# Conditioned transformer block with attention, state-space branch and gated feed-forward

A Trainium2 kernel in Tile, and a series of changes to it. Each change is traced through the code, then its result is given.

The kernel streams weight blocks of 256 by 512 from HBM into five "raw" slots, following the list `plan`, and `go` walks that list in order. Each block of kind "w" is split into a rounded F32R part `hi` on ScalarE and a remainder `lo` on VectorE, and TensorE adds the products hi·hi, hi·lo and lo·hi into "mm" PSUM tiles, of which there are two. The results are consumed by post functions that `later` files in `agenda` under a step number, while generators for the setup, the state-space scan and attention are advanced between steps by `run_bg` or finished by `drain`. Large activations share seven "e8" slots, short-lived ones share two "w4" slots, and the pools "ssm", "late" and "ffn" are opened in turn. Tile derives every semaphore from the reads and writes of the tiles, so the written order and the slot counts decide what can run.

## The inputs

The reference program's inputs, by name, type and shape:

~~~text
x: float32 [1, 256, 2048]
c: float32 [1, 2048]
positions: int32 [1, 256]
w_mod: float32 [1, 2048, 12288]
b_mod: float32 [1, 12288]
norm1_g: float32 [1, 2048]
w_in: float32 [1, 2048, 8192]
q_norm_g: float32 [1, 128]
k_norm_g: float32 [1, 128]
ssm_lambda_re: float32 [1, 64, 64]
ssm_lambda_im: float32 [1, 64, 64]
ssm_log_dt: float32 [1, 64]
ssm_b_re: float32 [1, 64, 64, 16]
ssm_b_im: float32 [1, 64, 64, 16]
ssm_c_re: float32 [1, 64, 16, 64]
ssm_c_im: float32 [1, 64, 16, 64]
ssm_d: float32 [1, 1024]
w_glu: float32 [1, 1024, 1024]
b_glu: float32 [1, 1024]
w_attn_br: float32 [1, 1024, 2048]
w_ssm_br: float32 [1, 1024, 2048]
w_out: float32 [1, 2048, 2048]
norm2_g: float32 [1, 2048]
w_up: float32 [1, 2048, 11264]
conv_w: float32 [1, 3, 11264]
conv_b: float32 [1, 11264]
w_down: float32 [1, 5632, 2048]
~~~

## The kernel

This version passes the check below. Parts that the changes do not touch are left out, as marked.

~~~python
import math
from contextlib import ExitStack
import numpy as np
import concourse.bass as bass
import concourse.tile as tile
from concourse import mybir
from concourse._compat import with_exitstack
F32 = mybir.dt.float32
F32R = mybir.dt.float32r
I32 = mybir.dt.int32
AF = mybir.ActivationFunctionType
ALU = mybir.AluOpType
AX = mybir.AxisListType
PSUM = bass.MemoryType.PSUM
D = 2048
S = 256
H = 8
DH = 128
HID = 5632
EPS = 1e-6
NEG = -1e30
RND = 12582912.0
def _parts(value, bits, n):
    out = []
    for i in range(n - 1):
        e = math.floor(math.log2(abs(value))) + 1
        q = 2.0 ** (e - bits)
        p = math.floor(value / q) * q
        out.append(p)
        value -= p
    out.append(float(np.float32(value)))
    return out
def constants():
    ident = np.eye(128, dtype=np.float32)
    tri = np.where(np.arange(128)[None, :] <= np.arange(128)[:, None], 0.0, NEG).astype(np.float32)
    mask = np.concatenate([tri, np.zeros((128, 128), np.float32), tri], axis=1)
    par = ((np.arange(128)[:, None] // 64) == ((np.arange(128)[None, :] // 16) % 2)).astype(np.float32)
    half = DH // 2
    inv = (10000.0 ** (-np.arange(half) / half)).astype(np.float32)
    return np.ascontiguousarray(np.concatenate(
        [ident, mask, par, par.T, np.broadcast_to(inv, (128, half))], axis=1))
class Count:
    def __init__(self, engine, price):
        self._engine, self._price, self.time = engine, price, 0.0
    def __getattr__(self, name):
        f = getattr(self._engine, name)
        def call(out, *a, **k):
            self.time += self._price(name, out, a, k)
            return f(out, *a, **k)
        return call
def _free(ap):
    n = 1
    for d in ap.shape[1:]:
        n *= d
    return n
def _dve_price(name, out, a, k):
    src = a[0] if a and hasattr(a[0], "shape") else out
    n = max(_free(out), _free(src))
    fast = name in ("tensor_scalar", "tensor_copy", "memset")
    return 0.065 + n / (1700.0 if fast else 950.0)
def _pe_price(name, out, a, k):
    rhs = a[1]
    n = _free(rhs)
    if name == "transpose":
        return 0.11
    if rhs.dtype == F32R:
        return 0.002 + n * 0.000418
    cols = out.shape[0]
    return (0.002 + n * 0.00167) / (4 if cols == 32 else 1) + 0.01
@with_exitstack
def block_kernel(ctx: ExitStack, tc: tile.TileContext, I, out):
    nc = tc.nc
    V, PE = Count(nc.vector, _dve_price), Count(nc.tensor, _pe_price)
    A, DMA = nc.scalar, nc.sync
    const = ctx.enter_context(tc.tile_pool(name="const", bufs=1))
    wp = ctx.enter_context(tc.tile_pool(name="wp", bufs=1))
    act = ctx.enter_context(tc.tile_pool(name="act", bufs=1))
    sm = ctx.enter_context(tc.tile_pool(name="sm", bufs=2))
    ps = ctx.enter_context(tc.tile_pool(name="ps", bufs=1, space=PSUM))
    def mm_tile(shape, name):
        return ps.tile(shape, F32, name=name, tag="mm", bufs=2)
    def bu_tile(shape, name):
        return ps.tile(shape, F32, name=name, tag="bu", bufs=1)
    def py_tile(shape, name):
        return ps.tile(shape, F32, name=name, tag="py", bufs=1)
    def m1_tile(shape, name):
        return ps.tile(shape, F32, name=name, tag="m1", bufs=1)
    def e8(name, dt=F32, shape=(128, 8, 256)):
        return act.tile(list(shape), dt, name=name, tag="e8", bufs=7)
    def w4(name, shape, dt=F32):
        return sm.tile(list(shape), dt, name=name, tag="w4", bufs=2)
    def wsrc(w, kb, c0):
        return w.rearrange("(k p) n -> p k n", p=128)[:, 2 * kb:2 * kb + 2, c0:c0 + 512]
    RAW = 5
    plan = []
    loaded = []
    place = {"load": 0}
    def load_next():
        kind, src, _ = plan[place["load"]]
        raw = wp.tile([128, 2, 512], F32, name="raw", tag="raw", bufs=RAW)
        DMA.dma_start(raw, src)
        loaded.append(raw)
        place["load"] += 1
    def load_until(i):
        while place["load"] <= i and place["load"] < len(plan):
            load_next()
    bg = []
    agenda = {}
    clock = {"step": 0}
    def later(n, fn):
        agenda.setdefault(clock["step"] + n, []).append(fn)
    def run_bg(force=False):
        V.time = max(V.time, PE.time - 3.0)
        for g in list(bg):
            while V.time < PE.time:
                try:
                    next(g)
                except StopIteration:
                    bg.remove(g)
                    break
    def drain(g):
        for _ in g:
            pass
        if g in bg:
            bg.remove(g)
    hi_lo = {}
    def split_hi(i):
        hi = wp.tile([128, 2, 512], F32R, name="whi", tag="whi", bufs=3)
        A.copy(hi, loaded[i])
        hi_lo[i] = [hi, None]
    def split_lo(i):
        lo = wp.tile([128, 2, 512], F32R, name="wlo", tag="wlo", bufs=3)
        V.tensor_sub(lo, loaded[i], hi_lo[i][0].bitcast(F32))
        hi_lo[i][1] = lo
        loaded[i] = None
    weights = []
    done = {"plan": 0, "hi": 0, "lo": 0}
    def add_weights(src, fn):
        weights.append(len(plan))
        plan.append(("w", src, fn))
    def add_mod(src, fn):
        plan.append(("m", src, fn))
    def go():
        while done["plan"] < len(plan):
            i = done["plan"]
            kind, _, fn = plan[i]
            if kind == "m":
                load_until(min(i + RAW - 1, len(plan) - 1))
                fn(loaded[i])
                loaded[i] = None
                done["plan"] += 1
                continue
            n = weights.index(i, max(0, done["lo"] - 4))
            while done["hi"] <= n + 2 and done["hi"] < len(weights):
                load_until(weights[done["hi"]])
                split_hi(weights[done["hi"]])
                done["hi"] += 1
                if done["hi"] <= n + 2:
                    split_lo(weights[done["lo"]])
                    done["lo"] += 1
            load_until(min(i + RAW - 1, len(plan) - 1))
            fn(*hi_lo.pop(i))
            for f in agenda.pop(clock["step"], []):
                f()
            run_bg()
            while done["lo"] < done["hi"]:
                split_lo(weights[done["lo"]])
                done["lo"] += 1
            clock["step"] += 1
            done["plan"] += 1
    def flush():
        while agenda:
            clock["step"] = min(agenda)
            for f in agenda.pop(clock["step"]):
                f()
    def chan_block(name, w, c0, kbs, act_hi, act_lo, post, k0=0, w0=None):
        st = {}
        def step(u, hi, lo):
            if u == 0:
                st["p"] = mm_tile([128, 4, 256], name)
            p = st["p"]
            for m in range(4):
                ms = slice(128 * m, 128 * m + 128)
                for k in range(2):
                    kk = k0 + 2 * u + k
                    first = u == 0 and k == 0
                    PE.matmul(p[:, m], hi[:, k, ms], act_hi(kk), start=first and m % 2 == 0,
                              stop=False, skip_group_check=True)
                    PE.matmul(p[:, m], hi[:, k, ms], act_lo(kk), start=False, stop=False,
                              skip_group_check=True)
                    PE.matmul(p[:, m], lo[:, k, ms], act_hi(kk), start=False,
                              stop=u == kbs - 1 and k == 1, skip_group_check=True)
            if u == kbs - 1:
                later(1, lambda: post(p))
        for u in range(kbs):
            add_weights(wsrc(w, (w0 if w0 is not None else k0 // 2) + u, c0),
                        lambda hi, lo, u=u: step(u, hi, lo))
    def tok_block(name, w, c0, kbs, act_hi, act_lo, post, k0=0):
        st = {}
        def step(u, hi, lo):
            if u == 0:
                st["p"] = mm_tile([128, 2, 512], name)
            p = st["p"]
            for k in range(2):
                kk = k0 + 2 * u + k
                for t in range(2):
                    ts = slice(128 * t, 128 * t + 128)
                    PE.matmul(p[:, t], act_hi(kk)[:, ts], hi[:, k], start=(u == 0 and k == 0), stop=False)
                    PE.matmul(p[:, t], act_hi(kk)[:, ts], lo[:, k], start=False, stop=False)
                    PE.matmul(p[:, t], act_lo(kk)[:, ts], hi[:, k], start=False,
                              stop=(u == kbs - 1 and k == 1))
            if u == kbs - 1:
                later(1, lambda: post(p))
        for u in range(kbs):
            add_weights(wsrc(w, k0 // 2 + u, c0), lambda hi, lo, u=u: step(u, hi, lo))
    cst = const.tile([128, 832], F32, name="cst")
    scr = [e8("scr", shape=(128, 2048)), e8("scr", shape=(128, 2048))]
    used = [0, 0]
    def take(i, n, *shape, dt=F32):
        size = int(np.prod(shape))
        a = scr[i][0:n, used[i]:used[i] + size]
        used[i] += size
        assert used[i] <= 2048
        a = a if dt == F32 else a.bitcast(dt)
        if len(shape) == 2:
            a = a.rearrange("p (a b) -> p a b", b=shape[1])
        if len(shape) == 3:
            a = a.rearrange("p (a b c) -> p a b c", b=shape[1], c=shape[2])
        return a
# ... lines 230 to 246 left out
    ones = const.tile([128, 128], F32, name="ones")
    nc.gpsimd.memset(ones, 1.0)
    cpad = const.tile([128, 16, 32], F32, name="cpad")
    nc.gpsimd.memset(cpad, 0.0)
    vec = const.tile([128, 3, 128], F32, name="vec")
    for i in range(3):
        p = py_tile([128, 128], "vps")
        PE.transpose(p, vrows[:, i], ident)
        V.tensor_copy(vec[:, i], p)
        if i == 0:
# ... lines 257 to 261 left out
    def rsqrt(y, v, t):
        V.tensor_scalar(y.bitcast(I32), v.bitcast(I32), -0.5, 1597463007.0, op0=ALU.mult, op1=ALU.add)
        for _ in range(3):
            V.scalar_tensor_tensor(t, y, -0.5, y, op0=ALU.mult, op1=ALU.mult)
            V.tensor_mul(t, t, v)
            V.scalar_tensor_tensor(y, t, 1.5, y, op0=ALU.add, op1=ALU.mult)
    two_pi = 2.0 * math.pi
    def reduce_2pi(x, k):
        for period, parts in ((two_pi * 8192.0, _parts(two_pi * 8192.0, 8, 6)),
                              (two_pi, _parts(two_pi, 10, 4)),
                              (two_pi, _parts(two_pi, 10, 4))):
            V.tensor_scalar(k, x, 1.0 / period, RND, op0=ALU.mult, op1=ALU.add)
            V.tensor_scalar(k, k, RND, None, op0=ALU.subtract)
            for c in parts:
                V.scalar_tensor_tensor(x, k, -c, x, op0=ALU.mult, op1=ALU.add)
        V.tensor_scalar(x, x, math.pi, -math.pi, op0=ALU.min, op1=ALU.max)
    def sincos(s, c, x, k):
        V.scalar_tensor_tensor(k, x, -1.0, x, op0=ALU.mult, op1=ALU.max)
        V.tensor_scalar(k, k, -1.0, math.pi / 2, op0=ALU.mult, op1=ALU.add)
        A.activation(s, x, AF.Sin)
        A.activation(c, k, AF.Sin)
# ... lines 283 to 298 left out
    def mod_block(part, j, finish):
        st = {}
        def step(kb, raw):
            if kb == 0:
                st["p"] = m1_tile([128, 512], "modp")
            for k in range(2):
                r0 = 32 * (2 * (kb % 2) + k)
                PE.matmul(st["p"][r0:r0 + 32], cpad[:, 2 * kb + k], raw[:, k], start=kb < 2, stop=kb >= 6,
                          tile_position=(0, r0))
            if kb == 7:
                rows = sm.tile([128, 512], F32, name="rows", tag="rows", bufs=1)
                A.copy(rows, st["p"])
                finish(rows)
        return [(wsrc(w_mod, kb, D * part + 512 * j), lambda raw, kb=kb: step(kb, raw)) for kb in range(8)]
    def cols_of(rows, part, j, dst):
        p = m1_tile([128, 4, 128], "modt")
        for m in range(4):
            PE.transpose(p[:, m], rows[:, 128 * m:128 * m + 128], ident)
        V.tensor_reduce(dst[:, 4 * j:4 * j + 4], p[:, :, 0:128:32], axis=AX.X, op=ALU.add)
        V.tensor_add(dst[:, 4 * j:4 * j + 4], dst[:, 4 * j:4 * j + 4],
                     b_mod[:, 16 * part + 4 * j:16 * part + 4 * j + 4])
    def mod_sum(part, j, dst, acc_tile):
        c0 = D * part + 512 * j
        st = {}
        def step(kb, raw):
# ... lines 324 to 330 left out
            if kb == 7:
                brow = sm.tile([1, 512], F32, name="brow", tag="rows", bufs=1)
                nc.gpsimd.dma_start(brow, I["b_mod"][:, c0:c0 + 512])
                def finish():
                    p = m1_tile([128, 512], "modb")
                    PE.matmul(p, ones, st["a"], start=True, stop=False)
                    PE.matmul(p, ones[0:1, :], brow, start=False, stop=True)
                    A.copy(dst[:, 512 * j:512 * j + 512], p)
                later(2, finish)
        return [(wsrc(w_mod, kb, c0), lambda raw, kb=kb: step(kb, raw)) for kb in range(8)]
    sh1 = const.tile([128, 16], F32, name="sh1")
    a1 = const.tile([128, 16], F32, name="a1")
    sh2 = const.tile([128, 16], F32, name="sh2")
    a2 = const.tile([128, 16], F32, name="a2")
    def scale_cols(dst, g, j):
        s = slice(4 * j, 4 * j + 4)
        V.scalar_tensor_tensor(dst[:, s], dst[:, s], 1.0, g[:, s], op0=ALU.add, op1=ALU.mult)
    ss = sm.tile([128, 2, 2], F32, name="ss", tag="ss")
    v2 = sm.tile([128, 2], F32, name="v2", tag="v2")
    r2 = sm.tile([128, 2], F32, name="r2", tag="r2")
    t2 = sm.tile([128, 2], F32, name="t2", tag="t2")
# ... lines 352 to 372 left out
    hT = [act.tile([128, 16, 256], F32R, name="hThi", tag="hThi"),
          act.tile([128, 16, 256], F32R, name="hTlo", tag="hTlo")]
    h_hi = lambda k: hT[0][:, k]
    h_lo = lambda k: hT[1][:, k]
    def make_h(j):
        for k in range(4 * j, 4 * j + 4):
            xk = xT[k // 8][:, k % 8]
            V.tensor_scalar(xk, xk, a1[:, k:k + 1], sh1[:, k:k + 1], op0=ALU.mult, op1=ALU.add)
            A.copy(hT[0][:, k], xk)
            V.tensor_sub(hT[1][:, k], xk, hT[0][:, k].bitcast(F32))
    def mod1(j):
        def sc(rows):
            cols_of(rows, 1, j, a1)
            scale_cols(a1, norm1_g, j)
        def sh(rows):
            cols_of(rows, 0, j, sh1)
            make_h(j)
        return mod_block(1, j, sc) + mod_block(0, j, sh)
    ssm_ctx = ExitStack()
    sp = ssm_ctx.enter_context(tc.tile_pool(name="ssm", bufs=1))
    Z = {}
    def setup():
# ... lines 395 to 399 left out
        P = {n: take(1, 32, 128) for n in ("lr", "li", "mag", "x", "k", "cos", "sin", "t", "cre", "cim", "den")}
# ... lines 401 to 427 left out
        yield 0
        sincos(cs[0], cs[1], ang, kk)
        sincos(P["sin"], P["cos"], P["x"], P["k"])
        V.tensor_mul(P["den"], P["lr"], P["lr"])
# ... lines 432 to 434 left out
        bsrc = [sp.tile([32, 128, 16], F32, name="bsrc", tag="s8", bufs=2) for _ in range(2)]
# ... lines 436 to 451 left out
        for i, n in enumerate(("mag", "cos", "sin", "cre", "cim")):
            PE.transpose(p[:, i], P[n], ident[0:32, 0:32])
        pt = sp.tile([128, 5, 32], F32, name="spt")
        V.tensor_copy(pt, p)
        yield 0
        mag, cre, cim = pt[:, 0], pt[:, 3], pt[:, 4]
        Z["mag"] = mag
        for i in range(2):
            ta = const.tile([128, 2, 128], F32, name=f"ta{i}")
            tb = const.tile([128, 2, 128], F32, name=f"tb{i}")
            g1 = gq[:, i:i + 1, 0:64].to_broadcast([128, 2, 64])
            g2 = gq[:, i:i + 1, 64:128].to_broadcast([128, 2, 64])
            V.tensor_mul(ta[:, :, 0:64], cs[1], g1)
            V.tensor_mul(ta[:, :, 64:128], cs[1], g2)
            V.scalar_tensor_tensor(tb[:, :, 0:64], cs[0], -1.0, g2, op0=ALU.mult, op1=ALU.mult)
            V.tensor_mul(tb[:, :, 64:128], cs[0], g1)
            Z["tab", i] = (ta, tb)
        yield 0
        pw = take(0, 128, 2, 32)
        tw = [take(0, 128, 32, 8), take(1, 128, 32, 8)]
        def square():
            t0, t1 = tw[0][:, :, 0], tw[1][:, :, 0]
            V.tensor_mul(t0, pw[:, 0], pw[:, 0])
            V.tensor_mul(t1, pw[:, 1], pw[:, 1])
            V.scalar_tensor_tensor(pw[:, 1], pw[:, 0], 2.0, pw[:, 1], op0=ALU.mult, op1=ALU.mult)
            V.tensor_sub(pw[:, 0], t0, t1)
        def table(c, s):
            V.memset(c[:, :, 0], 1.0)
            V.memset(s[:, :, 0], 0.0)
            n = 1
            while n < 16:
                t0, t1 = tw[0][:, :, 0:n], tw[1][:, :, 0:n]
                bc = pw[:, 0, :, None].to_broadcast([128, 32, n])
                bs = pw[:, 1, :, None].to_broadcast([128, 32, n])
                V.tensor_mul(t0, c[:, :, 0:n], bc)
                V.tensor_mul(t1, s[:, :, 0:n], bs)
# ... lines 488 to 494 left out
        for n in ("rc", "rs", "ns", "gc", "gs", "d0", "d16"):
            Z[n] = sp.tile([128, 32, 16], F32, name="z_" + n)
        V.tensor_copy(pw, pt[:, 1:3])
        yield from table(Z["rc"], Z["rs"])
        yield from table(Z["gc"], Z["gs"])
        V.tensor_scalar(Z["ns"], Z["rs"], -1.0, None, op0=ALU.mult)
        V.tensor_copy(Z["d0"], mag[:, :, None].to_broadcast([128, 32, 16]))
        V.memset(Z["d0"][:, :, 0], 0.0)
        m16 = tw[0][:, :, 0]
        V.tensor_mul(m16, mag, mag)
        for _ in range(3):
            V.tensor_mul(m16, m16, m16)
        V.tensor_copy(Z["d16"], tw[0][:, :, 0:1].to_broadcast([128, 32, 16]))
        V.memset(Z["d16"][:, :, 0], 0.0)
        yield 0
        bt = w4("bt", (128, 2, 16, 32))
        for i in range(2):
            p = py_tile([128, 16, 32], "btp")
            for h in range(16):
                PE.transpose(p[:, h], bsrc[i][:, :, h], ident[0:32, 0:32])
            A.copy(bt[:, i], p)
            yield 1
        crb = cre[:, None, :].to_broadcast([128, 16, 32])
        cib = cim[:, None, :].to_broadcast([128, 16, 32])
        b12 = w4("b12", (128, 2, 16, 32))
        Z["b"] = []
        bx2 = sp.tile([128, 2, 32, 2, 16], F32, name="bx", tag="s8", bufs=2)
        for i in range(2):
            b1, b2 = b12[:, 0], b12[:, 1]
            V.tensor_mul(b1, bt[:, i], crb)
            V.tensor_mul(b2, bt[:, 1 - i], cib)
            if i == 0:
                V.tensor_sub(b1, b1, b2)
            else:
                V.tensor_add(b1, b1, b2)
            bx = bx2[:, i]
            for g in range(2):
                V.tensor_scalar(bx[:, :, g], b1.rearrange("p h t -> p t h"), 1.0 - 2.0 * i, None, op0=ALU.mult)
            yield 1
            dst = sp.tile([128, 8, 128], F32, name=f"z_b{i}")
            for q in range(2):
                p = py_tile([128, 4, 128], "bxp")
                for m in range(4):
                    t = 4 * (4 * q + m)
                    PE.transpose(p[:, m], bx[:, t:t + 4].rearrange("p a b c -> p (a b c)"), ident)
                V.tensor_mul(dst[:, 4 * q:4 * q + 4], p, par_t[:, None, :].to_broadcast([128, 4, 128]))
                yield 1
            Z["b"].append(dst)
        for i, n in enumerate(("ssm_c_re", "ssm_c_im")):
            cs4 = w4("cs", (128, 8, 2, 64))
            src = I[n].rearrange("o (a b) h p -> (b h) (o a) p", b=8)
            A.dma_start(cs4[:, :, 0], src)
# ... lines 547 to 549 left out
            dst = sp.tile([128, 8, 128], F32, name=f"z_c{i}")
            for q in range(2):
                p = py_tile([128, 4, 128], "csp")
                for m in range(4):
                    PE.transpose(p[:, m], cs4[:, 4 * q + m].rearrange("p a b -> p (a b)"), ident)
                V.tensor_mul(dst[:, 4 * q:4 * q + 4], p, par[:, None, :].to_broadcast([128, 4, 128]))
                yield 1
            Z["cre" if i == 0 else "cim"] = dst
        p = py_tile([128, 3, 128], "cwp")
        for i in range(3):
            PE.transpose(p[:, i, 0:88], cw[:, i], ident[0:88, 0:88])
        Z["conv_w"] = const.tile([128, 3, 88], F32, name="conv_w")
        V.tensor_copy(Z["conv_w"], p[:, :, 0:88])
        yield 0
    def ssm_scan(u):
        s1 = sp.tile([128, 2, 2, 2, 256], F32, name="s1", tag="s8", bufs=2)
        s2 = sp.tile([128, 2, 2, 2, 256], F32, name="s2", tag="s8", bufs=2)
        w, z, q, x = s1[:, 0], s1[:, 1], s2[:, 0], s2[:, 1]
        st = {}
        def enter(n):
            ct, b = divmod(n, 2)
            st["bu"] = bu_tile([128, 2, 2, 256], "bu")
            for t in range(2):
                r0 = 64 * b + 32 * t
                for i in range(2):
                    PE.matmul(st["bu"][:, t, i], Z["b"][i][r0:r0 + 32, ct], u[r0:r0 + 32, ct],
                              start=True, stop=True, tile_position=(r0, 0))
        def leave(n):
            ct, b = divmod(n, 2)
            if b == 0:
                st["py"] = py_tile([128, 256], "py")
            py = st["py"]
            for j, (cn, a) in enumerate((("cre", lambda t: z[:, t, 0]), ("cre", lambda t: q[:, t, 1]),
                                         ("cim", lambda t: q[:, t, 0]), ("cim", lambda t: z[:, t, 1]))):
                for t in range(2):
                    r0 = 64 * b + 32 * t
                    PE.matmul(py[r0:r0 + 32], Z[cn][:, ct, r0:r0 + 32], a(t), start=j == 0, stop=j == 3,
                              tile_position=(0, r0))
        def finish(n):
            ct, b = divmod(n, 2)
            if b == 1:
                V.scalar_tensor_tensor(u[:, ct], u[:, ct], ssm_d[:, ct:ct + 1], st["py"],
                                       op0=ALU.mult, op1=ALU.add)
                A.activation(u[:, ct], u[:, ct], AF.Gelu_apprx_tanh)
        enter(0)
        yield 1
        for n in range(16):
            tt = slice(2 * n, 2 * n + 2)
            bu = st["bu"]
            dec = sp.tile([128, 2, 512], F32, name="dec", tag="dec", bufs=1)
            A.copy(dec.rearrange("p t (r s) -> p t r s", s=16),
                   Z["d0"][:, tt, None, :].to_broadcast([128, 2, 32, 16]))
            dec = dec.rearrange("p t n -> p (t n)")
            four = lambda a: a.rearrange("p t i (c s) -> p t (i c) s", s=16)
            flat = lambda a: a.rearrange("p t i n -> p (t i n)")
            half = lambda a, i: a[:, :, i].rearrange("p t (c s) -> p t c s", s=16)
            full = lambda a: Z[a][:, tt, None, :].to_broadcast([128, 2, 32, 16])
            tab = lambda a: Z[a][:, tt, None, :].to_broadcast([128, 2, 16, 16])
            V.tensor_mul(four(w), four(bu), full("rc"))
            V.tensor_mul(half(x, 0), half(bu, 1), tab("rs"))
# ... lines 610 to 620 left out
            f1, f2, f3 = (sp.tile([128, 2, 2, 16], F32, name="f" + k, tag="f" + k, bufs=1) for k in "123")
            g = lambda a: Z[a][:, None, tt, :].to_broadcast([128, 2, 2, 16])
            lin = lambda a: a.rearrange("p t c -> p (t c)")
            V.tensor_mul(f1, e, g("gc"))
# ... lines 625 to 652 left out
    rq = sm.tile([128, 2, 8], F32, name="rq", tag="rq", bufs=1)
    def qk_finish(raw, i, dst):
        ta, tb = Z["tab", i]
        s16 = sm.tile([128, 2, 8], F32, name="s16", tag="s16", bufs=1)
        r16 = rq if i == 0 else sm.tile([128, 2, 8], F32, name="r16", tag="r16", bufs=1)
        t16 = sm.tile([128, 2, 8], F32, name="t16", tag="t16", bufs=1)
# ... lines 659 to 691 left out
    def attention(qT, kT, v, y_hi, y_lo):
        cut = (slice(0, 128), slice(128, 384))
        for h in range(H):
# ... lines 695 to 700 left out
            mx = sm.tile([128, 2], F32, name="mx", tag="mx")
            l = sm.tile([128, 2], F32, name="l", tag="l")
# ... lines 703 to 731 left out
    for src, fn in m0[8:16]:
        add_mod(src, fn)
    go()
    set_gen = setup()
    bg.append(set_gen)
    w_in = I["w_in"][0]
    accs = {}
    def gather(key, b, c, p):
# ... lines 740 to 747 left out
        if c == 0:
            A.copy(dst, flat)
        else:
            V.tensor_add(dst, dst, flat)
        if c == 3 and b == 1:
            finished(key)
    gens = {}
    def finished(key):
        if key == "u":
            uT = accs["u"].rearrange("p (c n) -> p c n", c=8)
            gens["uT"] = uT
            gens["scan"] = ssm_scan(uT)
            bg.append(gens["scan"])
        if key == "k":
            gens["kT"] = e8("kT")
            gens["kf"] = qk_finish(accs["k"].rearrange("p (t n) -> p t n", t=2), 1, gens["kT"])
            bg.insert(0, gens["kf"])
        if key == "q":
            drain(gens["kf"])
            gens["qT"] = e8("qT")
            gens["qf"] = qk_finish(accs["q"].rearrange("p (t n) -> p t n", t=2), 0, gens["qT"])
            bg.insert(0, gens["qf"])
        if key == "v":
            def attn():
                yield from gens["qf"]
                gens["ya"] = [e8("ya_hi", F32R), e8("ya_lo", F32R)]
                yield from attention(gens["qT"], gens["kT"], accs["v"].rearrange("p (t n) -> p t n", t=2),
                                     *gens["ya"])
            if gens["qf"] in bg:
                bg.remove(gens["qf"])
            gens["attn"] = attn()
            bg.insert(0, gens["attn"])
    cols = {"u": 3072, "k": 1024, "q": 0, "v": 2048}
    for c in range(4):
        nxt = mod1(c + 1) if c < 3 else []
        n_slots, m = 16, 0
        if c == 3:
            drain(set_gen)
        slot = 0
        for key in ("u", "k", "q", "v"):
            for b in range(2):
                block = chan_block if key == "u" else tok_block
                before = len(plan)
                block(key + "p", w_in, cols[key] + 512 * b, 2, h_hi, h_lo,
                      lambda p, key=key, b=b, c=c: gather(key, b, c, p), k0=4 * c)
                if nxt:
                    take_w = plan[before:]
                    del plan[before:]
                    del weights[-2:]
                    for item in take_w:
                        slot += 1
                        weights.append(len(plan))
                        plan.append(item)
                        while m < min(16, math.ceil(16 * slot / 14)):
                            add_mod(*nxt[m])
                            m += 1
        go()
    sig_s = [None, None]
    mA = [None, None]
    def sig_post(b, p):
        if b % 2 == 0:
            if b == 2:
                drain(gens["attn"])
            sig_s[b // 2] = e8("sig_s")
        A.activation(sig_s[b // 2][:, 4 * (b % 2):4 * (b % 2) + 4], p, AF.Sigmoid)
    mods = []
    for j in range(4):
        def sc(rows, j=j):
            cols_of(rows, 4, j, a2)
            scale_cols(a2, norm2_g, j)
        mods += mod_block(4, j, sc)
        mods += mod_block(3, j, lambda rows, j=j: cols_of(rows, 3, j, sh2))
    def with_mods(add, n):
        before, wb = len(plan), len(weights)
        add()
        items = plan[before:]
        del plan[before:]
        del weights[wb:]
        for item in items:
            weights.append(len(plan))
            plan.append(item)
            place["mod"] = place.get("mod", 0.0) + n
            while place["mod"] >= 1.0:
                place["mod"] -= 1.0
                if mods:
                    add_mod(*mods.pop(0))
    for b in range(2):
        chan_block("gsp", w_in, 6144 + 512 * b, 8, h_hi, h_lo, lambda p, b=b: sig_post(b, p))
    go()
    drain(gens["attn"])
    ya = gens["ya"]
    for b in range(2, 4):
        with_mods(lambda: chan_block("gsp", w_in, 6144 + 512 * b, 8, h_hi, h_lo,
                                     lambda p, b=b: sig_post(b, p)), 1)
        go()
    w_a, w_s, w_glu = I["w_attn_br"][0], I["w_ssm_br"][0], I["w_glu"][0]
    st_g = {}
    def ga_post(b, p):
        st_g[b] = w4("sga", (128, 4, 256))
        A.activation(st_g[b], p, AF.Sigmoid)
    def pa_post(b, p):
        if b % 2 == 0:
            mA[b // 2] = e8("mA")
        V.tensor_mul(mA[b // 2][:, 4 * (b % 2):4 * (b % 2) + 4], st_g.pop(b), p)
    for b in range(4):
        def both():
            chan_block("gap", w_in, 4096 + 512 * b, 8, h_hi, h_lo, lambda p, b=b: ga_post(b, p))
            chan_block("pap", w_a, 512 * b, 4, lambda k: ya[0][:, k], lambda k: ya[1][:, k],
                       lambda p, b=b: pa_post(b, p))
        with_mods(both, 1)
        go()
    flush()
    for src, fn in mods:
        add_mod(src, fn)
    go()
    drain(gens["scan"])
    ssm_ctx.close()
    late_ctx = ExitStack()
    late = late_ctx.enter_context(tc.tile_pool(name="late", bufs=1))
    def l8(name, dt=F32, shape=(128, 8, 256)):
        return late.tile(list(shape), dt, name=name, tag="l8", bufs=4)
    yh, yl, ysh, ysl = (l8(n, F32R) for n in ("yh", "yl", "ysh", "ysl"))
    g1b = late.tile([128, 2048], F32, name="g1b")
    uT = gens["uT"]
    for ct in range(8):
        A.copy(yh[:, ct], uT[:, ct])
        V.tensor_sub(yl[:, ct], uT[:, ct], yh[:, ct].bitcast(F32))
    def glu_post(b, p):
        sg4 = w4("sg", (128, 4, 256))
        for m in range(4):
            ct = 4 * b + m
            sg = sg4[:, m]
            A.activation(sg, p[:, m], AF.Sigmoid, bias=b_glu[:, ct:ct + 1])
            V.tensor_mul(sg, sg, uT[:, ct])
            A.copy(ysh[:, ct], sg)
            V.tensor_sub(ysl[:, ct], sg, ysh[:, ct].bitcast(F32))
    mods = []
    for j in range(4):
        mods += mod_sum(2, j, g1b, lambda: late.tile([128, 512], F32, name="acc", tag="acc", bufs=2))
    mh, ml = [None, None], [None, None]
    def pp_post(b, p):
        if b % 2 == 0:
            mh[b // 2], ml[b // 2] = e8("mh", F32R), e8("ml", F32R)
        ms = slice(4 * (b % 2), 4 * (b % 2) + 4)
        t = w4("mt", (128, 4, 256))
        V.tensor_mul(t, p, sig_s[b // 2][:, ms])
        V.tensor_add(t, t, mA[b // 2][:, ms])
        A.copy(mh[b // 2][:, ms], t)
        V.tensor_sub(ml[b // 2][:, ms], t, mh[b // 2][:, ms].bitcast(F32))
    for b in range(2):
        with_mods(lambda: chan_block("glup", w_glu, 512 * b, 4, lambda k: yh[:, k], lambda k: yl[:, k],
                                     lambda p, b=b: glu_post(b, p)), 0.6)
    for b in range(4):
        with_mods(lambda: chan_block("ppp", w_s, 512 * b, 4, lambda k: ysh[:, k], lambda k: ysl[:, k],
                                     lambda p, b=b: pp_post(b, p)), 0.6)
    go()
    x2, xT2 = [], []
    ssq = sm.tile([128, 2, 4], F32, name="ssq", tag="ssq")
    def x2c(c0, n):
        return x2[c0 // 1024][:, :, c0 % 1024:c0 % 1024 + n]
    def load_x():
        for i in range(2):
            x2.append(e8("x2", shape=(128, 2, 1024)))
            nc.gpsimd.dma_start(x2[i], xsrc[:, :, 1024 * i:1024 * i + 1024])
            xT2.append(l8("xT2"))
    def out_post(b, p):
        cs = slice(512 * b, 512 * b + 512)
        tmp = w4("otmp", (128, 2, 512))
        V.tensor_mul(tmp, p, g1b[:, None, cs].to_broadcast([128, 2, 512]))
        V.tensor_add(x2c(512 * b, 512), x2c(512 * b, 512), tmp)
        for t in range(2):
            junk = w4("junk2", (128, 512))
            A.activation(junk, x2c(512 * b, 512)[:, t], AF.Square, accum_out=ssq[:, t, b:b + 1])
        def turn():
            for c in range(2):
                pt = bu_tile([128, 2, 256], "x2p") if c else py_tile([128, 2, 256], "x2p")
                for m in range(2):
                    for t in range(2):
                        c0 = 512 * b + 256 * c + 128 * m
                        PE.transpose(pt[:, m, 128 * t:128 * t + 128], x2c(c0, 128)[:, t], ident)
                k = 4 * (b % 2) + 2 * c
                A.copy(xT2[b // 2][:, k:k + 2], pt)
        later(2, turn)
    for b in range(4):
        with_mods(lambda: tok_block("outp", I["w_out"][0], 512 * b, 8, lambda k: mh[k // 8][:, k % 8],
                                    lambda k: ml[k // 8][:, k % 8], lambda p, b=b: out_post(b, p)), 0.75)
        if b == 0:
            later(2, load_x)
        go()
    flush()
    late_ctx.close()
    v2 = sm.tile([128, 2], F32, name="v2", tag="v2")
    r2 = sm.tile([128, 2], F32, name="r2", tag="r2")
    t2 = sm.tile([128, 2], F32, name="t2", tag="t2")
    V.tensor_reduce(v2, ssq, axis=AX.X, op=ALU.add)
    V.tensor_scalar(v2, v2, 1.0 / D, EPS, op0=ALU.mult, op1=ALU.add)
    rsqrt(r2, v2, t2)
    pr = m1_tile([128, 256], "pr")
    dg = w4("dg", (128, 2, 128))
    for t in range(2):
        V.tensor_scalar(dg[:, t], ident, r2[:, t:t + 1], None, op0=ALU.mult)
        PE.matmul(pr[:, 128 * t:128 * t + 128], ones, dg[:, t], start=True, stop=True)
    rb = w4("rb", (128, 256))
    V.tensor_copy(rb, pr)
    h2 = [act.tile([128, 16, 256], F32R, name="h2hi", tag="hThi"),
          act.tile([128, 16, 256], F32R, name="h2lo", tag="hTlo")]
    h2_hi = lambda k: h2[0][:, k]
    h2_lo = lambda k: h2[1][:, k]
    for k in range(16):
        xk = xT2[k // 8][:, k % 8]
        V.tensor_mul(xk, xk, rb)
        V.tensor_scalar(xk, xk, a2[:, k:k + 1], sh2[:, k:k + 1], op0=ALU.mult, op1=ALU.add)
        A.copy(h2[0][:, k], xk)
        V.tensor_sub(h2[1][:, k], xk, h2[0][:, k].bitcast(F32))
    ffn = ctx.enter_context(tc.tile_pool(name="ffn", bufs=1))
    w_up, w_down = I["w_up"][0], I["w_down"][0]
    g2b = ffn.tile([128, 2048], F32, name="g2b")
    mods = []
    for j in range(4):
        mods += mod_sum(5, j, g2b, lambda: ffn.tile([128, 512], F32, name="acc", tag="acc", bufs=2))
    conv_w = Z["conv_w"]
    def conv(p, dst, m, ct):
        A.activation(dst, p[:, m], AF.Identity, bias=conv_b[:, ct:ct + 1], scale=conv_w[:, 2, ct:ct + 1])
        V.scalar_tensor_tensor(dst[:, 1:256], p[:, m, 0:255], conv_w[:, 1, ct:ct + 1], dst[:, 1:256],
                               op0=ALU.mult, op1=ALU.add)
        V.scalar_tensor_tensor(dst[:, 2:256], p[:, m, 0:254], conv_w[:, 0, ct:ct + 1], dst[:, 2:256],
                               op0=ALU.mult, op1=ALU.add)
    gates, gx = {}, {}
    def gate_post(j, p):
        gates[j] = ffn.tile([128, 4, 256], F32, name="gate", tag="gate", bufs=2)
        for m in range(4):
            conv(p, gates[j][:, m], m, 44 + 4 * j + m)
            A.activation(gates[j][:, m], gates[j][:, m], AF.Silu)
    def val_post(j, n, p):
        val = ffn.tile([128, 4, 256], F32, name="val", tag="val", bufs=1)
        if n < 5:
            gx[j] = e8("g", F32R, (128, 2, 4, 256))
        else:
            gx[j] = ffn.tile([128, 2, 4, 256], F32R, name="g", tag="g", bufs=1)
        for m in range(4):
            conv(p, val[:, m], m, 4 * j + m)
            V.tensor_mul(val[:, m], val[:, m], gates[j][:, m])
            A.copy(gx[j][:, 0, m], val[:, m])
            V.tensor_sub(gx[j][:, 1, m], val[:, m], gx[j][:, 0, m].bitcast(F32))
    def down_post(hf, b, p):
        cs = slice(512 * b, 512 * b + 512)
        tmp = w4("dtmp", (128, 2, 512))
        V.tensor_mul(tmp, p, g2b[:, None, cs].to_broadcast([128, 2, 512]))
        V.tensor_add(x2c(512 * b, 512), x2c(512 * b, 512), tmp)
        if hf == 1:
            DMA.dma_start(out.rearrange("o (t p) n -> p (o t) n", p=128)[:, :, cs], x2c(512 * b, 512))
    for hf, (j0, j1) in enumerate(((0, 6), (6, 11))):
        for j in range(j0, j1):
            with_mods(lambda: chan_block("gp", w_up, HID + 512 * j, 8, h2_hi, h2_lo,
                                         lambda p, j=j: gate_post(j, p)), 0.36)
            with_mods(lambda: chan_block("vp", w_up, 512 * j, 8, h2_hi, h2_lo,
                                         lambda p, j=j, n=j - j0: val_post(j, n, p)), 0.36)
        for b in range(4):
            tok_block("dp", w_down, 512 * b, 2 * (j1 - j0),
                      lambda k: gx[k // 4][:, 0, k % 4], lambda k: gx[k // 4][:, 1, k % 4],
                      lambda p, hf=hf, b=b: down_post(hf, b, p), k0=4 * j0)
    go()
    flush()
_INS = ['x', 'c', 'positions', 'w_mod', 'b_mod', 'norm1_g', 'w_in', 'q_norm_g', 'k_norm_g',
        'ssm_lambda_re', 'ssm_lambda_im', 'ssm_log_dt', 'ssm_b_re', 'ssm_b_im', 'ssm_c_re', 'ssm_c_im',
        'ssm_d', 'w_glu', 'b_glu', 'w_attn_br', 'w_ssm_br', 'w_out', 'norm2_g', 'w_up',
        'conv_w', 'conv_b', 'w_down']
def kernel(**inputs):
# ... lines 1016 to 1021 left out
    for name, a in given.items():
        arrays[f"in_{name}_dram"] = a
        aps[name] = nc.dram_tensor(f"in_{name}_dram", a.shape, mybir.dt.from_np(a.dtype),
                                   kind="ExternalInput").ap()
    out = nc.dram_tensor("out_0_dram", (1, S, D), F32, kind="ExternalOutput").ap()
# ... lines 1027 to 1031 left out
~~~

## The check

Each version is built for the chip and then run in the instruction-level simulator with its race detector on. The run must end, and the outputs must be finite and agree with the reference within bounds. A version can fail by a data race (a PSUM bank conflict among them), a semaphore race, a deadlock, NaN or inf, wrong values, a read of memory that it has not written, or a refusal by the build. The simulator fills memory that was never written with NaN and refuses most reads of bytes that still belong to an earlier tile. Tile gives a tile its slot at its first write; tiles of one tag take their slots in the order in which the code first writes them, while other ready work may be reordered; a deadlock over slots is found when the kernel is built.

## Change 1, to the kernel above

This one passes the check and is taken as given; some later changes start from it.

~~~diff
--- before.py
+++ after.py
@@ -70,6 +70,7 @@
 @with_exitstack
 def block_kernel(ctx: ExitStack, tc: tile.TileContext, I, out):
     nc = tc.nc
+    ctx.enter_context(tc.manual_schedule())
     V, PE = Count(nc.vector, _dve_price), Count(nc.tensor, _pe_price)
     A, DMA = nc.scalar, nc.sync
     const = ctx.enter_context(tc.tile_pool(name="const", bufs=1))
@@ -110,13 +111,14 @@
     def later(n, fn):
         agenda.setdefault(clock["step"] + n, []).append(fn)
     def run_bg(force=False):
-        V.time = max(V.time, PE.time - 3.0)
         for g in list(bg):
-            while V.time < PE.time:
+            while force or V.time < PE.time + 0.5:
                 try:
-                    next(g)
+                    wait = next(g)
                 except StopIteration:
                     bg.remove(g)
+                    break
+                if wait:
                     break
     def drain(g):
         for _ in g:
@@ -826,9 +828,7 @@
         for item in items:
             weights.append(len(plan))
             plan.append(item)
-            place["mod"] = place.get("mod", 0.0) + n
-            while place["mod"] >= 1.0:
-                place["mod"] -= 1.0
+            for _ in range(n):
                 if mods:
                     add_mod(*mods.pop(0))
     for b in range(2):
@@ -896,10 +896,10 @@
         V.tensor_sub(ml[b // 2][:, ms], t, mh[b // 2][:, ms].bitcast(F32))
     for b in range(2):
         with_mods(lambda: chan_block("glup", w_glu, 512 * b, 4, lambda k: yh[:, k], lambda k: yl[:, k],
-                                     lambda p, b=b: glu_post(b, p)), 0.6)
+                                     lambda p, b=b: glu_post(b, p)), 1)
     for b in range(4):
         with_mods(lambda: chan_block("ppp", w_s, 512 * b, 4, lambda k: ysh[:, k], lambda k: ysl[:, k],
-                                     lambda p, b=b: pp_post(b, p)), 0.6)
+                                     lambda p, b=b: pp_post(b, p)), 1)
     go()
     x2, xT2 = [], []
     ssq = sm.tile([128, 2, 4], F32, name="ssq", tag="ssq")
@@ -930,7 +930,7 @@
         later(2, turn)
     for b in range(4):
         with_mods(lambda: tok_block("outp", I["w_out"][0], 512 * b, 8, lambda k: mh[k // 8][:, k % 8],
-                                    lambda k: ml[k // 8][:, k % 8], lambda p, b=b: out_post(b, p)), 0.75)
+                                    lambda k: ml[k // 8][:, k % 8], lambda p, b=b: out_post(b, p)), 1)
         if b == 0:
             later(2, load_x)
         go()
@@ -999,9 +999,9 @@
     for hf, (j0, j1) in enumerate(((0, 6), (6, 11))):
         for j in range(j0, j1):
             with_mods(lambda: chan_block("gp", w_up, HID + 512 * j, 8, h2_hi, h2_lo,
-                                         lambda p, j=j: gate_post(j, p)), 0.36)
+                                         lambda p, j=j: gate_post(j, p)), 1)
             with_mods(lambda: chan_block("vp", w_up, 512 * j, 8, h2_hi, h2_lo,
-                                         lambda p, j=j, n=j - j0: val_post(j, n, p)), 0.36)
+                                         lambda p, j=j, n=j - j0: val_post(j, n, p)), 1)
         for b in range(4):
             tok_block("dp", w_down, 512 * b, 2 * (j1 - j0),
                       lambda k: gx[k // 4][:, 0, k % 4], lambda k: gx[k // 4][:, 1, k % 4],
~~~

## Change 2, on top of change 1

~~~diff
--- before.py
+++ after.py
@@ -529,7 +529,7 @@
                 V.tensor_sub(b1, b1, b2)
             else:
                 V.tensor_add(b1, b1, b2)
-            bx = bx2[:, i]
+            bx = w4("bx", (128, 32, 2, 16))
             for g in range(2):
                 V.tensor_scalar(bx[:, :, g], b1.rearrange("p h t -> p t h"), 1.0 - 2.0 * i, None, op0=ALU.mult)
             yield 1
~~~

This change makes `bx` in `setup` a fresh "w4" tile for each `i`, where it was a half of the "s8" tile `bx2`. Two things are to be checked: whether the two "w4" slots can serve each `bx` while `bt` and `b12` still have later readers, and whether the "s8" slots pass correctly from `bsrc` to `s1` and `s2` with `bx2` never written.

`w4` draws from pool "sm" with `bufs=2`. `bt` takes one slot at `A.copy(bt[:, i], p)`, and `b12` takes the other when `V.tensor_mul(b1, bt[:, i], crb)` runs for `i = 0`. The next first write of that tag is the `V.tensor_scalar` into `bx[:, :, g]`, still at `i = 0`, and it needs a third tile's slot.

Both holders are used again at `i = 1`. There `V.tensor_mul(b1, bt[:, i], crb)` reads `bt[:, 1]` and overwrites `b1`, which is `b12[:, 0]`. The `tensor_scalar` of `i = 0` reads that same `b1`, so the overwrite must follow it. The circle closes: `bx` waits for `bt` or `b12`; each of them waits for that multiply; the multiply waits for the `tensor_scalar`; the `tensor_scalar` waits for the slot of `bx`. Two slots are held, and neither can be released.

In "s8", the two `bsrc` tiles are read by the transposes into `btp`, and `bx2`, never written, takes no slot before `s1` and `s2`. That place is in order, but `setup` cannot get past `bx`.

Verdict: it deadlocks.

Result: the version deadlocked.

~~~text
DeadlockException: Deadlock detected!
Tile raw_1033 (needed by I-1034, InstDMACopy from kernel.py::102) is waiting for a slot of tag 'raw' (without tag= or offset=, a tile's tag is its name) of pool 'wp' (bufs=5); all of that tag's slots are held by raw_1015, raw_1021, raw_1023, raw_1025, raw_1031.
Tile bx_1012 (needed by I-1013, InstTensorScalarPtr from kernel.py::49) is waiting for a slot of tag 'w4' of pool 'sm' (bufs=2); all of that tag's slots are held by b12_1007, bt_918.
If the tiles on a line above must be live at the same time, raise bufs= for their tag or give some of them another tag.
  line 1027, in kernel: with tile.TileContext(nc) as tc:
~~~

## Change 3, on top of change 1

~~~diff
--- before.py
+++ after.py
@@ -913,11 +913,11 @@
     def out_post(b, p):
         cs = slice(512 * b, 512 * b + 512)
         tmp = w4("otmp", (128, 2, 512))
-        V.tensor_mul(tmp, p, g1b[:, None, cs].to_broadcast([128, 2, 512]))
-        V.tensor_add(x2c(512 * b, 512), x2c(512 * b, 512), tmp)
         for t in range(2):
-            junk = w4("junk2", (128, 512))
-            A.activation(junk, x2c(512 * b, 512)[:, t], AF.Square, accum_out=ssq[:, t, b:b + 1])
+            xt = x2c(512 * b, 512)[:, t]
+            V.tensor_mul(tmp[:, t], p[:, t], g1b[:, cs])
+            V.tensor_add(xt, xt, tmp[:, t])
+            A.activation(tmp[:, t], xt, AF.Square, accum_out=ssq[:, t, b:b + 1])
         def turn():
             for c in range(2):
                 pt = bu_tile([128, 2, 256], "x2p") if c else py_tile([128, 2, 256], "x2p")
@@ -925,8 +925,9 @@
                     for t in range(2):
                         c0 = 512 * b + 256 * c + 128 * m
                         PE.transpose(pt[:, m, 128 * t:128 * t + 128], x2c(c0, 128)[:, t], ident)
-                k = 4 * (b % 2) + 2 * c
-                A.copy(xT2[b // 2][:, k:k + 2], pt)
+                for m in range(2):
+                    k = 4 * b + 2 * c + m
+                    A.activation(xT2[k // 8][:, k % 8], pt[:, m], AF.Copy, scale=a2[:, k:k + 1])
         later(2, turn)
     for b in range(4):
         with_mods(lambda: tok_block("outp", I["w_out"][0], 512 * b, 8, lambda k: mh[k // 8][:, k % 8],
~~~

This change splits `out_post` by token half, writes the squares into `tmp` instead of `junk2`, and scales by `a2` when `turn` copies into `xT2`. Two things are to be checked: whether each column of `xT2` is multiplied by `a2` exactly once between `turn` and the writes of `h2`, and whether the `Square` write to `tmp[:, t]` follows the add that reads it.

In `turn`, `k = 4 * b + 2 * c + m` runs over 0 to 15 once for `b` in 0..3, and `k // 8` and `k % 8` name the same columns as the replaced copy. An ACTIVATE computes func(scale · in + bias), as the Trainium skill states in "ScalarE: Activation LUTs", so each column of `xT2` now arrives already multiplied by `a2[:, k:k + 1]`.

The loop that builds `h2` is untouched. It runs `V.tensor_mul(xk, xk, rb)` and then a `V.tensor_scalar` on `xk` that multiplies by `a2[:, k:k + 1]` and adds `sh2[:, k:k + 1]`. Each of the 16 columns thus becomes a2²·x·r + sh2, where a2·x·r + sh2 is meant. `scale_cols` makes `a2` equal to (1 + scale)·g, which is not 1 in general.

The `Square` reads `xt`, which `V.tensor_add(xt, xt, tmp[:, t])` writes, and that add is also the last reader of `tmp[:, t]`. The overwrite therefore follows it, and `ssq` is right. The doubled factor goes through `h2_hi` and `h2_lo` into every feed-forward product and so into the output.

Verdict: it gives wrong values.

Result: the version gave wrong values.

~~~text
output 0 (1, 256, 2048): relative error 9.343e+01 (under 2e-2 is asked for); farthest at (0, 209, 97): -16925.859375 for -147.49082946777344
~~~

## Change 4, on top of change 1

~~~diff
--- before.py
+++ after.py
@@ -156,18 +156,13 @@
             while done["hi"] <= n + 2 and done["hi"] < len(weights):
                 load_until(weights[done["hi"]])
                 split_hi(weights[done["hi"]])
+                split_lo(weights[done["hi"]])
                 done["hi"] += 1
-                if done["hi"] <= n + 2:
-                    split_lo(weights[done["lo"]])
-                    done["lo"] += 1
             load_until(min(i + RAW - 1, len(plan) - 1))
             fn(*hi_lo.pop(i))
             for f in agenda.pop(clock["step"], []):
                 f()
             run_bg()
-            while done["lo"] < done["hi"]:
-                split_lo(weights[done["lo"]])
-                done["lo"] += 1
             clock["step"] += 1
             done["plan"] += 1
     def flush():
~~~

This change calls `split_lo` right after `split_hi` for the same weight block and drops the separate `done["lo"]` bookkeeping. Two things are to be checked: whether the matmuls that free the "wlo" slot taken by block `n + 2` precede that `split_lo` in the written order, and whether `weights.index(i, max(0, done["lo"] - 4))` finds the right `n` with `done["lo"]` fixed at 0.

The "wlo" tag has `bufs=3`. In the pass for weight block `n`, the inner loop runs while `done["hi"] <= n + 2`, so past the first weight pass of a `go` call it splits only block `n + 2`. The three earlier tiles of the tag belong to blocks `n - 1`, `n` and `n + 1`. The matmuls that read the `lo` of block `n - 1` were written by `fn(*hi_lo.pop(i))` in the previous weight pass, before this `split_lo`. Those matmuls need an "mm" slot, and the post that frees one is filed with `later(1, ...)`; every block has at least two steps, so that post is also written earlier. The first weight pass of a `go` call splits blocks `n`, `n + 1` and `n + 2`; their slots are empty when `n` is 0, and otherwise were those of blocks whose matmuls an earlier call wrote.

`done["lo"]` stays 0, so the search starts at `max(0, -4)`, which is 0. Each entry of `weights` is `len(plan)` taken just before `plan` grows, and regrouped entries are deleted before they are appended again. The list is strictly increasing, so `index` finds the one match. `split_lo` gets the same index as `split_hi`, before `done["hi"]` moves, so both parts exist when they are popped.

Verdict: it passes the check.

Result: the version passed the check.

## Change 5, to the kernel above

~~~diff
--- before.py
+++ after.py
@@ -850,11 +850,19 @@
             mA[b // 2] = e8("mA")
         V.tensor_mul(mA[b // 2][:, 4 * (b % 2):4 * (b % 2) + 4], st_g.pop(b), p)
     for b in range(4):
+        chan_block("gsp", w_in, 6144 + 512 * b, 8, h_hi, h_lo, lambda p, b=b: sig_post(b, p))
+    go()
+    chan_block("gap", w_in, 4096, 8, h_hi, h_lo, lambda p: ga_post(0, p))
+    go()
+    drain(gens["attn"])
+    ya = gens["ya"]
+    for b in range(4):
         def both():
-            chan_block("gap", w_in, 4096 + 512 * b, 8, h_hi, h_lo, lambda p, b=b: ga_post(b, p))
+            if b:
+                chan_block("gap", w_in, 4096 + 512 * b, 8, h_hi, h_lo, lambda p, b=b: ga_post(b, p))
             chan_block("pap", w_a, 512 * b, 4, lambda k: ya[0][:, k], lambda k: ya[1][:, k],
                        lambda p, b=b: pa_post(b, p))
-        with_mods(both, 1)
+        with_mods(both, 1.6)
         go()
     flush()
     for src, fn in mods:
@@ -913,11 +921,11 @@
     def out_post(b, p):
         cs = slice(512 * b, 512 * b + 512)
         tmp = w4("otmp", (128, 2, 512))
-        V.tensor_mul(tmp, p, g1b[:, None, cs].to_broadcast([128, 2, 512]))
-        V.tensor_add(x2c(512 * b, 512), x2c(512 * b, 512), tmp)
         for t in range(2):
-            junk = w4("junk2", (128, 512))
-            A.activation(junk, x2c(512 * b, 512)[:, t], AF.Square, accum_out=ssq[:, t, b:b + 1])
+            xt = x2c(512 * b, 512)[:, t]
+            V.tensor_mul(tmp[:, t], p[:, t], g1b[:, cs])
+            V.tensor_add(xt, xt, tmp[:, t])
+            A.activation(tmp[:, t], xt, AF.Square, accum_out=ssq[:, t, b:b + 1])
         def turn():
             for c in range(2):
                 pt = bu_tile([128, 2, 256], "x2p") if c else py_tile([128, 2, 256], "x2p")
~~~

This change adds four "gsp" blocks and an early first "gap" block before the "pap" loop, raises that loop's mod rate to 1.6, and splits `out_post` by token half. Two things are to be checked: whether the seven "e8" slots suffice when `sig_post` allocates `sig_s` in these blocks, and whether the five "raw" slots cover the unread mod tiles ahead of weight block `n + 2`.

`sig_post` calls `e8("sig_s")` at even `b`, so the repeated blocks make a second pair. The first pair is touched only by its `AF.Sigmoid` writes, all written before the second pair's first write; `pp_post` later reads whatever `sig_s` then holds. Attention has been drained by then. The tiles in use are at most `uT`, `ya_hi`, `ya_lo` and two pairs, which is seven. The two `mA` tiles come afterwards, when the first pair can be released, so the count stays at seven.

`place["mod"]` enters the loop at 0. At 1.6 per block the mods after successive blocks number 1, 2, 1, 2, 2, repeating. Two 2s in a row put block `n + 2` six entries past block `n`. When it is loaded, the unread tiles are four mods and itself, five in all, which equals `RAW`. Blocks `n` and `n + 1` hold nothing, since `split_hi` and `split_lo` for both are already written.

In `out_post` the `Square` needs `xt` from the add that reads `tmp[:, t]`, so its overwrite comes after that read.

Verdict: it passes the check.

Result: the version passed the check.

## Change 6, on top of change 1

~~~diff
--- before.py
+++ after.py
@@ -171,9 +171,9 @@
             clock["step"] += 1
             done["plan"] += 1
     def flush():
-        while agenda:
-            clock["step"] = min(agenda)
-            for f in agenda.pop(clock["step"]):
+        for k in sorted(agenda):
+            clock["step"] = k
+            for f in agenda.pop(k):
                 f()
     def chan_block(name, w, c0, kbs, act_hi, act_lo, post, k0=0, w0=None):
         st = {}
@@ -520,7 +520,6 @@
         cib = cim[:, None, :].to_broadcast([128, 16, 32])
         b12 = w4("b12", (128, 2, 16, 32))
         Z["b"] = []
-        bx2 = sp.tile([128, 2, 32, 2, 16], F32, name="bx", tag="s8", bufs=2)
         for i in range(2):
             b1, b2 = b12[:, 0], b12[:, 1]
             V.tensor_mul(b1, bt[:, i], crb)
@@ -529,7 +528,7 @@
                 V.tensor_sub(b1, b1, b2)
             else:
                 V.tensor_add(b1, b1, b2)
-            bx = bx2[:, i]
+            bx = w4("bx", (128, 32, 2, 16))
             for g in range(2):
                 V.tensor_scalar(bx[:, :, g], b1.rearrange("p h t -> p t h"), 1.0 - 2.0 * i, None, op0=ALU.mult)
             yield 1
~~~

This change makes `flush` walk a sorted list of the `agenda` keys taken at entry, and makes `bx` a "w4" tile per `i`, removing `bx2`. Two things are to be checked: whether the two "w4" slots can serve each `bx` while `bt` and `b12` have later readers, and whether a `turn` queued by `out_post` inside `flush` runs before `h2` is built from `xT2`.

The "w4" tag has two slots. `bt` takes one at `A.copy(bt[:, i], p)`, and `b12` takes the other at `V.tensor_mul(b1, bt[:, i], crb)` for `i = 0`. The `V.tensor_scalar` of the same pass makes the first write to `bx`, a third tile. `bt` and `b12` are both used at `i = 1`, where the multiply reads `bt[:, 1]` and overwrites `b1`. That overwrite must wait until the `tensor_scalar` of `i = 0` has read `b1`. So `bx` waits for a slot, both slots wait for the multiply, the multiply waits for the `tensor_scalar`, and that instruction waits for `bx`.

At the `flush` after the output projection, one key is pending, holding `out_post` for `b = 3`. It files `turn` two steps later, under a key that the sorted list lacks. `turn` stays queued while the `h2` loop reads `xT2[1][:, 4:8]`, which only that `turn` fills. This is a second fault.

The circle in `setup` is met first, because a deadlock over slots is found when the kernel is built, before any value is read.

Verdict: it deadlocks.

Result: the version deadlocked.

~~~text
DeadlockException: Deadlock detected!
Tile raw_1032 (needed by I-1033, InstDMACopy from kernel.py::102) is waiting for a slot of tag 'raw' (without tag= or offset=, a tile's tag is its name) of pool 'wp' (bufs=5); all of that tag's slots are held by raw_1014, raw_1020, raw_1022, raw_1024, raw_1030.
Tile bx_1011 (needed by I-1012, InstTensorScalarPtr from kernel.py::49) is waiting for a slot of tag 'w4' of pool 'sm' (bufs=2); all of that tag's slots are held by b12_1007, bt_918.
If the tiles on a line above must be live at the same time, raise bufs= for their tag or give some of them another tag.
  line 1026, in kernel: with tile.TileContext(nc) as tc:
~~~
